# A change to a kernel

A Trainium2 kernel in Tile. Each change is traced through the code before it is run; then its result is given, and at the end why.

## The inputs

From the reference program:

~~~python
D_MODEL = 2048
BATCH = 1
SEQ = 256
DEPTH = 1
ROPE_THETA = 500000.0
NORM_EPS = 1e-6
BLOCK = 128
MAX_POS_OFFSET = 1024
MLA_HEADS = D_MODEL // 128
MLA_NOPE = 128
MLA_ROPE = 64
MLA_V = 128
MLA_QK = MLA_NOPE + MLA_ROPE
MLA_KV_RANK = D_MODEL // 4
MLA_WIDTH = MLA_HEADS * MLA_V
DIL_GROUPS = ((128, 1), (512, 4), (2048, 16))
DIL_N_GROUPS = 3
DIL_HEADS = D_MODEL // 256
DIL_HEAD_DIM = 128
DIL_ROT = DIL_HEAD_DIM // 4
DIL_WIDTH = DIL_HEADS * DIL_HEAD_DIM
DIL_QKV = 3 * DIL_N_GROUPS * DIL_WIDTH
IN_SIZES = (MLA_HEADS * MLA_QK, MLA_KV_RANK + MLA_ROPE, MLA_WIDTH, DIL_QKV, DIL_WIDTH, D_MODEL, D_MODEL)
IN_SPLITS = (3072, 3648, 5696, 14912, 15936, 17984)
IN_TOTAL = 20032
kernel_name = 'hybrid_mla_dilated_gated_block'
_drawn_inputs = setup_inputs
def setup_inputs(seed: int = 0) -> dict:
    key = jax.random.key(seed)
    ks = jax.random.split(key, 16)
    def nrm(k, shape, fan_in):
        return jax.random.normal(k, shape, jnp.float32) * (fan_in ** -0.5)
    x = jax.random.normal(ks[0], (BATCH, SEQ, D_MODEL), jnp.float32)
    c = jax.random.normal(ks[1], (BATCH, D_MODEL), jnp.float32)
    offset = jax.random.randint(ks[2], (BATCH, 1), 0, MAX_POS_OFFSET, dtype=jnp.int32)
    positions = jnp.arange(SEQ, dtype=jnp.int32)[None, :] + offset
    w_ada = nrm(ks[3], (DEPTH, D_MODEL, 3 * D_MODEL), D_MODEL)
    b_ada = 0.02 * jax.random.normal(ks[4], (DEPTH, 3 * D_MODEL), jnp.float32)
    g_pre = 1.0 + 0.02 * jax.random.normal(ks[5], (DEPTH, D_MODEL), jnp.float32)
    g_post = 1.0 + 0.02 * jax.random.normal(ks[6], (DEPTH, D_MODEL), jnp.float32)
    w_in = nrm(ks[7], (DEPTH, D_MODEL, IN_TOTAL), D_MODEL)
    g_kv = 1.0 + 0.02 * jax.random.normal(ks[8], (DEPTH, MLA_KV_RANK), jnp.float32)
    w_kv_b = nrm(ks[9], (DEPTH, MLA_KV_RANK, MLA_HEADS * (MLA_NOPE + MLA_V)), MLA_KV_RANK)
    w_mla_proj = nrm(ks[10], (DEPTH, MLA_WIDTH, D_MODEL), MLA_WIDTH)
    w_dil_proj = nrm(ks[11], (DEPTH, DIL_WIDTH, D_MODEL), DIL_WIDTH)
    w_o = nrm(ks[12], (DEPTH, D_MODEL, D_MODEL), D_MODEL)
    return {'x': x, 'c': c, 'positions': positions, 'w_ada': w_ada, 'b_ada': b_ada,
            'g_pre': g_pre, 'g_post': g_post, 'w_in': w_in, 'g_kv': g_kv, 'w_kv_b': w_kv_b,
            'w_mla_proj': w_mla_proj, 'w_dil_proj': w_dil_proj, 'w_o': w_o}
def setup_inputs(seed=0):
    import zlib
    import numpy as np
    out = dict(_drawn_inputs(seed))
    spreads = {}
    factors = {'g_pre': 3.903, 'g_post': 5.243, 'g_kv': 8.0}
    for name, (base, spread) in spreads.items():
        noise = np.random.default_rng([zlib.crc32(name.encode()), seed]).standard_normal(out[name].shape)
        drawn = base * np.exp(spread * noise) if base else spread * noise
        out[name] = __import__('jax').numpy.asarray(drawn.astype(out[name].dtype))
    for name, factor in factors.items():
        out[name] = (out[name] * factor).astype(out[name].dtype)
    return out
~~~

## The kernel

This version passes the check below.

~~~python
from contextlib import ExitStack
import numpy as np
import concourse.bass as bass
import concourse.tile as tile
from concourse import mybir
from concourse._compat import with_exitstack
F32 = mybir.dt.float32
F32R = mybir.dt.float32r
I32 = mybir.dt.int32
AF = mybir.ActivationFunctionType
ALU = mybir.AluOpType
P = 128
S = 256
D = 2048
KC = D // P
EPS = 1e-6
THETA = 500000.0
NEG = -1e30
C_KVA = 3072
C_ZMLA = 3648
C_QKV = 5696
C_ZDIL = 14912
C_GLM = 15936
C_GLD = 17984
SC_MLA = 192.0 ** -0.5
SC_DIL = 128.0 ** -0.5
UL = 4
UK = 2
RAW = UL * 512
HALF = UK * 512
RAW_BUFS = 4
W_BUFS = 4
LEAD = 2
FIN = 1
H_BUFS = 3
QK_BUFS = 4
U_BUFS = 25
PIECES = ((0, 4), (4, 4), (8, 4), (12, 4))
T_ID = 0
T_FRQ = T_ID + P
T_ZER = T_FRQ + 32
T_MD0 = T_ZER + P
T_MD1 = T_MD0 + 3 * P
T_END = T_MD1 + 3 * S
def constant_table():
    t = np.zeros((P, T_END), np.float32)
    t[:, T_ID:T_ID + P] = np.eye(P, dtype=np.float32)
    r = 64
    inv = np.float32(1.0) / (np.float32(THETA) ** (np.arange(0, r, 2, dtype=np.float32) / np.float32(r)))
    t[:, T_FRQ:T_FRQ + 32] = inv.astype(np.float32)[None, :]
    rel0 = np.arange(P)[:, None] - np.arange(P)[None, :]
    rel1 = P + np.arange(P)[:, None] - np.arange(S)[None, :]
    def masks(rel):
        causal = rel >= 0
        return [causal & (rel <= 128), causal & (rel % 4 == 0), causal & (rel % 16 == 0)]
    t[:, T_MD0:T_MD0 + 3 * P] = np.where(np.concatenate(masks(rel0), 1), 0.0, NEG)
    t[:, T_MD1:T_MD1 + 3 * S] = np.where(np.concatenate(masks(rel1), 1), 0.0, NEG)
    return t
@with_exitstack
def hybrid_block(ctx: ExitStack, tc: tile.TileContext, x, c, positions, w_ada, b_ada, g_pre, g_post,
                 w_in, g_kv, w_kv_b, w_mla_proj, w_dil_proj, w_o, table, out):
    nc = tc.nc
    V, A, T = nc.vector, nc.scalar, nc.tensor
    cp = ctx.enter_context(tc.tile_pool(name="cp", bufs=1))
    wp = ctx.enter_context(tc.tile_pool(name="wp", bufs=2))
    up = ctx.enter_context(tc.tile_pool(name="up", bufs=U_BUFS))
    sp = ctx.enter_context(tc.tile_pool(name="sp", bufs=2))
    ps = ctx.enter_context(tc.tile_pool(name="ps", bufs=1, space=bass.MemoryType.PSUM))
    def slot(shape, name, dt=F32):
        return up.tile(shape, dt, tag="u", name=name)
    def acc_tile(name):
        return ps.tile([P, 2, 512], F32, tag="acc", bufs=2, name=name)
    def tp_tile(shape, name):
        return ps.tile(shape, F32, tag="b", bufs=4, name=name)
    xr = x[0].rearrange("(t p) d -> p t d", p=P)
    xn = []
    rows = cp.tile([68, P], F32, tag="rows", name="rows")
    tid = cp.tile([P, T_ZER], F32, tag="tid", name="tid")
    msk = cp.tile([P, T_END - T_ZER], F32, tag="msk", name="msk")
    nc.scalar.dma_start(rows[0:16], c[0].rearrange("(r p) -> r p", p=P))
    nc.scalar.dma_start(tid, table[:, 0:T_ZER])
    nc.scalar.dma_start(rows[16:48], b_ada[0, 0:4096].rearrange("(r p) -> r p", p=P))
    nc.scalar.dma_start(rows[48:64], g_pre[0].rearrange("(r p) -> r p", p=P))
    nc.scalar.dma_start(rows[64:68], g_kv[0].rearrange("(r p) -> r p", p=P))
    ident = tid[:, 0:P]
    frq = tid[:, T_FRQ:T_FRQ + 32]
    ones = cp.tile([P, P], F32, tag="ones", name="ones")
    V.memset(ones, 1.0)
    A.activation(rows[0:16], rows[0:16], AF.Silu)
    cols = cp.tile([P, 68], F32, tag="cols", name="cols")
    pt = tp_tile([P, 68], "pt_cols")
    T.transpose(pt, rows, ident[0:68, 0:68])
    V.tensor_copy(cols, pt)
    ccol = cols[:, 0:16]
    bsh, bsc, gpre = cols[:, 16:32], cols[:, 32:48], cols[:, 48:64]
    gkv = cols[:, 64:68]
    def rsqrt_mean(dst, ssq, n, name, w=2):
        hv = cp.tile([P, w], F32, tag=f"{name}v", name=f"{name}v")
        a = cp.tile([P, w], F32, tag=f"{name}w", name=f"{name}w")
        V.tensor_scalar(hv, ssq, 0.5 / n, 0.5 * EPS, op0=ALU.mult, op1=ALU.add)
        V.tensor_scalar(dst.bitcast(I32), hv.bitcast(I32), -0.5, 1597463007.0 - 2.0 ** 22,
                        op0=ALU.mult, op1=ALU.add)
        for _ in range(3):
            for t in range(w):
                y = dst[:, t:t + 1]
                V.tensor_scalar(a[:, t:t + 1], hv[:, t:t + 1], y, y, op0=ALU.mult, op1=ALU.mult)
            for t in range(w):
                y = dst[:, t:t + 1]
                V.scalar_tensor_tensor(y, a[:, t:t + 1], 1.5, y, op0=ALU.subtract, op1=ALU.mult, reverse0=True)
    colmul = cp.tile([P, KC], F32, tag="colmul", name="colmul")
    colsh = cp.tile([P, KC], F32, tag="colsh", name="colsh")
    def ada_steps(pi):
        a, nk = PIECES[pi]
        n = nk * P
        kb = RAW // (2 * n)
        acc = slot([P, 2, n], f"ada{pi}")
        steps = []
        src = w_ada[0].rearrange("(k p) (j d) -> p k j d", p=P, d=D)
        flat = acc.rearrange("p j n -> p (j n)")
        def one(k0, kn):
            raw = wp.tile([P, RAW], F32, tag="raw", bufs=RAW_BUFS, name=f"raw_a{pi}_{k0}")
            v = raw[:, :kn * 2 * n].rearrange("p (k j n) -> p k j n", j=2, n=n)
            for k in range(kn):
                nc.sync.dma_start(v[:, k], src[:, k0 + k, 0:2, a * P:a * P + n])
            for k in range(kn):
                kk = k0 + k
                w = raw[:, k * 2 * n:(k + 1) * 2 * n]
                if kk == 0:
                    V.tensor_scalar(flat, w, ccol[:, kk:kk + 1], None, op0=ALU.mult)
                else:
                    V.scalar_tensor_tensor(flat, w, ccol[:, kk:kk + 1], flat, op0=ALU.mult, op1=ALU.add)
        for k0 in range(0, KC, kb):
            steps.append(lambda k0=k0: one(k0, min(kb, KC - k0)))
        def finish():
            pt = tp_tile([P, 2, nk], f"pt_ada{pi}")
            for j in range(2):
                for b in range(nk):
                    T.matmul(pt[:, j, b:b + 1], acc[:, j, b * P:(b + 1) * P], ones[:, 0:1],
                             start=True, stop=True)
            V.tensor_add(colsh[:, a:a + nk], pt[:, 0, :], bsh[:, a:a + nk])
            sc = sp.tile([P, 4], F32, tag="adasc", name=f"adasc{pi}")
            V.tensor_add(sc[:, :nk], pt[:, 1, :], bsc[:, a:a + nk])
            V.scalar_tensor_tensor(colmul[:, a:a + nk], sc[:, :nk], 1.0, gpre[:, a:a + nk],
                                   op0=ALU.add, op1=ALU.mult)
        return steps, finish
    hT_h = [None] * 4
    hT_l = [None] * 4
    def make_h(pi):
        a, nk = PIECES[pi]
        for k in range(a, a + nk):
            q, b = divmod(k, 4)
            if b == 0:
                hT_h[q] = slot([P, 4, S], f"hTh{q}", F32R)
                hT_l[q] = slot([P, 4, S], f"hTl{q}", F32R)
            h = sp.tile([P, S], F32, tag="h", bufs=H_BUFS, name=f"h{k}")
            A.activation(hT_h[q][:, b, :], xnT[q][:, b, :], AF.Identity, bias=colsh[:, k:k + 1],
                         scale=colmul[:, k:k + 1])
            V.tensor_scalar(h, xnT[q][:, b, :], colmul[:, k:k + 1], colsh[:, k:k + 1],
                            op0=ALU.mult, op1=ALU.add)
            V.tensor_tensor(hT_l[q][:, b, :], h, hT_h[q][:, b, :].bitcast(F32), ALU.subtract)
    class Opd:
        def __init__(self, hi, lo):
            self.hi, self.lo = hi, lo
        def get(self, part, k, t):
            return part[k // 4][:, k % 4, t * P:(t + 1) * P]
    hT = Opd(hT_h, hT_l)
    def load(w, k0, nk, c0, n, name):
        raw = wp.tile([P, RAW], F32, tag="raw", bufs=RAW_BUFS, name=f"raw_{name}")
        nc.sync.dma_start(raw[:, :nk * n].rearrange("p (k n) -> p k n", n=n),
                          w[k0 * P:(k0 + nk) * P, c0:c0 + n].rearrange("(k p) n -> p k n", p=P))
        return raw
    def split_w(raw, m, name):
        whi = wp.tile([P, HALF], F32R, tag="whi", bufs=W_BUFS, name=f"whi_{name}")
        wlo = wp.tile([P, HALF], F32R, tag="wlo", bufs=W_BUFS, name=f"wlo_{name}")
        A.copy(whi[:, :m], raw)
        V.tensor_tensor(wlo[:, :m], raw, whi[:, :m].bitcast(F32), ALU.subtract)
        return whi, wlo
    def load_split(w, k0, nk, c0, n, name):
        raw = load(w, k0, nk, c0, n, name)
        step = HALF // 512 if n > 256 else HALF // 256
        parts = []
        for k in range(0, nk, step):
            kn = min(step, nk - k)
            parts.append((k0 + k, kn) + split_w(raw[:, k * n:(k + kn) * n], kn * n, f"{name}_{k}"))
        return parts
    def multiply(acc, opd, whi, wlo, k0, nk, n, start, stop, ts=(0, 1)):
        for ph in range(3):
            wt = wlo if ph == 2 else whi
            part = opd.lo if ph == 1 else opd.hi
            for k in range(nk):
                for t in ts:
                    T.matmul(acc[:, t, :n], opd.get(part, k0 + k, t), wt[:, k * n:(k + 1) * n],
                             start=start and ph == 0 and k == 0, stop=stop and ph == 2 and k == nk - 1)
    def unit(acc, opd, w, k0, nk, c0, n, start, stop, name):
        for k, kn, whi, wlo in load_split(w, k0, nk, c0, n, name):
            multiply(acc, opd, whi, wlo, k, kn, n, start and k == k0, stop and k + kn == k0 + nk)
    def group(opd, w, nk, c0, n, name):
        acc = acc_tile(f"acc_{name}")
        for k0 in range(0, nk, UL):
            unit(acc, opd, w, k0, UL, c0, n, k0 == 0, k0 + UL == nk, f"{name}_{k0}")
        return acc
    win = w_in[0]
    for q in range(4):
        t = slot([P, 2, 512], f"xn{q}")
        nc.sync.dma_start(t, xr[:, :, q * 512:(q + 1) * 512])
        xn.append(t)
    ssx = cp.tile([P, 2, 4], F32, tag="ssx", name="ssx")
    for q in range(4):
        for t in range(2):
            j = sp.tile([P, 768], F32, tag="sm", name=f"junk_x{q}{t}")
            A.activation(j[:, 0:512], xn[q][:, t, :], AF.Square, accum_out=ssx[:, t, q:q + 1])
    ssq = cp.tile([P, 2], F32, tag="ssq", name="ssq")
    V.reduce_sum(ssq, ssx, axis=mybir.AxisListType.X)
    rstd = cp.tile([P, 2], F32, tag="rstd", name="rstd")
    rsqrt_mean(rstd, ssq, D, "rx")
    xnT = [None] * 4
    def make_xnT(q):
        for t in range(2):
            A.activation(xn[q][:, t, :], xn[q][:, t, :], AF.Copy, scale=rstd[:, t:t + 1])
        xnT[q] = slot([P, 4, S], f"xnT{q}")
        for hp in range(2):
            pt = tp_tile([P, 2, 2, P], f"pt_x{q}{hp}")
            for b in range(2):
                for t in range(2):
                    cc = (hp * 2 + b) * P
                    T.transpose(pt[:, b, t, :], xn[q][:, t, cc:cc + P], ident)
            A.copy(xnT[q][:, 2 * hp:2 * hp + 2, :], pt.rearrange("p b t n -> p b (t n)"))
    make_xnT(0)
    gacc = [None, None]
    gg = [None, None]
    def gate_sum(n, k0):
        if k0 == 0 and n % 2 == 0:
            gacc[n // 2] = slot([P, 2, 512], f"gacc{n}")
        acc = gacc[n // 2][:, n % 2, :]
        raw = wp.tile([P, RAW], F32, tag="raw", bufs=RAW_BUFS, name=f"raw_g{n}_{k0}")
        v = raw.rearrange("p (k n) -> p k n", n=512)
        col = 2 * D + n * 512
        nc.sync.dma_start(
            v, w_ada[0, k0 * P:(k0 + UL) * P, col:col + 512].rearrange("(k p) n -> p k n", p=P))
        for k in range(UL):
            kk = k0 + k
            if kk == 0:
                V.tensor_scalar(acc, v[:, k, :], ccol[:, kk:kk + 1], None, op0=ALU.mult)
            else:
                V.scalar_tensor_tensor(acc, v[:, k, :], ccol[:, kk:kk + 1], acc, op0=ALU.mult, op1=ALU.add)
    def gate_finish(m):
        gg[m] = slot([P, 2, 512], f"gg{m}")
        for src, w, op in ((b_ada[0:1, 2 * D:3 * D], 0, ALU.add), (g_post[0:1, :], 1, ALU.mult)):
            b = slot([P, 2, 512], f"bg{m}{w}")
            nc.scalar.dma_start(b.rearrange("p a n -> p (a n)"),
                                src[:, m * 1024:(m + 1) * 1024].to_broadcast([P, 1024]))
            if w == 0:
                for a in range(2):
                    pt = tp_tile([P, 512], f"pt_g{m}{a}")
                    T.matmul(pt, ones, gacc[m][:, a, :], start=True, stop=True)
                    V.tensor_add(gg[m][:, a, :], pt, b[:, a, :])
            else:
                V.tensor_mul(gg[m], gg[m], b)
    gate_todo = [(n, k0) for n in range(4) for k0 in range(0, KC, UL)]
    def gate_some(cnt):
        for _ in range(min(cnt, len(gate_todo))):
            gate_sum(*gate_todo.pop(0))
    cosD = cp.tile([P, 2, 4, 32], F32, tag="cosD", name="cosD")
    sinD = cp.tile([P, 2, 4, 32], F32, tag="sinD", name="sinD")
    cosM = cp.tile([P, 2, 2, 64], F32, tag="cosM", name="cosM")
    sinM = cp.tile([P, 2, 2, 64], F32, tag="sinM", name="sinM")
    def rotary_tables():
        nc.sync.dma_start(msk, table[:, T_ZER:T_END])
        posi = cp.tile([2, P], I32, tag="posi", name="posi")
        nc.sync.dma_start(posi, positions[0].rearrange("(r p) -> r p", p=P))
        posf = cp.tile([2, P], F32, tag="posf", name="posf")
        V.tensor_copy(posf, posi)
        pt = tp_tile([P, 2], "pt_pos")
        T.transpose(pt, posf, ident[0:2, 0:2])
        posc = cp.tile([P, 2], F32, tag="posc", name="posc")
        V.tensor_copy(posc, pt)
        ang = cp.tile([P, 2, 32], F32, tag="ang", name="ang")
        nr = cp.tile([P, 2, 32], F32, tag="nr", name="nr")
        sn = cp.tile([P, 2, 32], F32, tag="sn", name="sn")
        cs = cp.tile([P, 2, 32], F32, tag="cs", name="cs")
        for t in range(2):
            V.tensor_scalar(ang[:, t, :], frq, posc[:, t:t + 1], None, op0=ALU.mult)
        magic = 12582912.0
        V.tensor_scalar(nr, ang, float(1.0 / (2.0 * np.pi)), magic, op0=ALU.mult, op1=ALU.add)
        V.tensor_scalar(nr, nr, magic, None, op0=ALU.subtract)
        c1 = 6.28125
        c2 = float(np.round((2.0 * np.pi - c1) * 2 ** 19) / 2 ** 19)
        c3 = float(2.0 * np.pi - c1 - c2)
        for cc in (c1, c2, c3):
            V.scalar_tensor_tensor(ang, nr, -cc, ang, op0=ALU.mult, op1=ALU.add)
        V.tensor_scalar(ang, ang, 3.1415925, -3.1415925, op0=ALU.min, op1=ALU.max)
        A.activation(sn, ang, AF.Sin)
        A.activation(cs, ang, AF.Sin, scale=0.5)
        V.tensor_mul(cs, cs, cs)
        V.tensor_scalar(cs, cs, -2.0, 1.0, op0=ALU.mult, op1=ALU.add)
        for h in range(2):
            for d in range(2):
                V.tensor_copy(cosM[:, :, h, d * 32:(d + 1) * 32], cs)
                V.tensor_scalar(sinM[:, :, h, d * 32:(d + 1) * 32], sn, 2.0 * d - 1.0, None, op0=ALU.mult)
        cs2 = cs.rearrange("p t (i two) -> p t i two", two=2)[:, :, :, 0]
        sn2 = sn.rearrange("p t (i two) -> p t i two", two=2)[:, :, :, 0]
        for h in range(4):
            for d in range(2):
                V.tensor_copy(cosD[:, :, h, d * 16:(d + 1) * 16], cs2)
                V.tensor_scalar(sinD[:, :, h, d * 16:(d + 1) * 16], sn2, 2.0 * d - 1.0, None, op0=ALU.mult)
    def rope(dst, src, cos, sin, r, name):
        m = src.shape[1]
        hf = r // 2
        t1 = sp.tile([P, 256], F32, tag="rt1", bufs=1, name=f"rt1_{name}")[:, :m * r].rearrange("p (m r) -> p m r", r=r)
        t2 = sp.tile([P, 256], F32, tag="rt2", bufs=1, name=f"rt2_{name}")[:, :m * r].rearrange("p (m r) -> p m r", r=r)
        V.tensor_tensor(t1, src, cos, ALU.mult)
        V.tensor_tensor(t2[:, :, 0:hf], src[:, :, hf:r], sin[:, :, 0:hf], ALU.mult)
        V.tensor_tensor(t2[:, :, hf:r], src[:, :, 0:hf], sin[:, :, hf:r], ALU.mult)
        V.tensor_tensor(dst, t1, t2, ALU.add)
    cosDm = cosD.rearrange("p t h r -> p (t h) r")
    sinDm = sinD.rearrange("p t h r -> p (t h) r")
    cosMm = cosM.rearrange("p t h r -> p (t h) r")
    sinMm = sinM.rearrange("p t h r -> p (t h) r")
    def dil_rope(quad):
        for s in range(2):
            for g in range(3):
                v = dil[s, g, quad].rearrange("p t (h e) -> p (t h) e", e=P)[:, :, 0:32]
                rope(v, v, cosDm, sinDm, 32, f"d{s}{g}{quad}")
    def split(hi, lo, src):
        A.copy(hi, src)
        V.tensor_tensor(lo, src, hi.bitcast(F32), ALU.subtract)
    def transpose_split(src, hi, lo, name):
        for hp in range(2):
            pt = tp_tile([P, 2, 2, P], f"pt_{name}{hp}")
            for b in range(2):
                for t in range(2):
                    cc = (hp * 2 + b) * P
                    T.transpose(pt[:, b, t, :], src[:, t, cc:cc + P], ident)
            v = pt.rearrange("p b t n -> p b (t n)")
            split(hi[:, 2 * hp:2 * hp + 2, :], lo[:, 2 * hp:2 * hp + 2, :], v)
    def softmax(srcs, mask, n, scale, name):
        sm = sp.tile([P, 768], F32, tag="sm", name=f"sm_{name}")
        st = sp.tile([P, 4], F32, tag="st", bufs=4, name=f"st_{name}")
        c0, top = 0, -3e38
        for src in srcs:
            w = src.shape[-1]
            V.tensor_tensor_reduce(sm[:, c0:c0 + w], src, mask[:, c0:c0 + w], 1.0, top,
                                   op0=ALU.add, op1=ALU.max, accum_out=st[:, 0:1])
            c0, top = c0 + w, st[:, 0:1]
        V.tensor_scalar(st[:, 1:2], st[:, 0:1], -scale, None, op0=ALU.mult)
        A.activation(sm[:, :n], sm[:, :n], AF.Exp, bias=st[:, 1:2], scale=scale, accum_out=st[:, 2:3])
        V.reciprocal(st[:, 3:4], st[:, 2:3])
        return sm, st[:, 3:4]
    def probs_t(sm, nb, name):
        pT = sp.tile([P, 6, P], F32, tag="pT", name=f"pT_{name}")
        for b0 in range(0, nb, 3):
            pt = tp_tile([P, 3, P], f"pt_p{name}{b0}")
            for b in range(3):
                T.transpose(pt[:, b, :], sm[:, (b0 + b) * P:(b0 + b + 1) * P], ident)
            A.copy(pT[:, b0:b0 + 3, :], pt)
        return pT
    def qk_t(qs, ks, name):
        pt = tp_tile([P, 4, P], f"pt_qk{name}")
        for t in range(2):
            T.transpose(pt[:, t, :], qs[t], ident)
            T.transpose(pt[:, 2 + t, :], ks[t], ident)
        qk = sp.tile([P, 4, P], F32, tag="qk", bufs=QK_BUFS, name=f"qk{name}")
        A.copy(qk, pt)
        return qk.rearrange("p (a t) n -> p a (t n)", a=2)
    md0 = msk[:, P:4 * P]
    md1 = msk[:, 4 * P:4 * P + 3 * S]
    mm = [msk[:, P:2 * P], msk[:, 0:2 * P]]
    bbT_h, bbT_l = [None, None], [None, None]
    def dil_attention(quad):
        bb = slot([P, 2, 512], f"bb{quad}")
        for h in range(4):
            hs = slice(h * P, (h + 1) * P)
            nm = f"D{quad}{h}"
            qk = [qk_t([dil[0, g, quad][:, t, hs] for t in range(2)],
                       [dil[1, g, quad][:, t, hs] for t in range(2)], f"{nm}{g}") for g in range(3)]
            for t in range(2):
                nk = (t + 1) * P
                n = 3 * nk
                srcs = []
                for gs in ((0, 1, 2),) if t == 0 else ((0, 1), (2,)):
                    sc = tp_tile([P, len(gs) * nk], f"s_{nm}{t}{gs[0]}")
                    for i, g in enumerate(gs):
                        T.matmul(sc[:, i * nk:(i + 1) * nk], qk[g][:, 0, t * P:(t + 1) * P],
                                 qk[g][:, 1, 0:nk], start=True, stop=True)
                    srcs.append(sc)
                sm, rl = softmax(srcs, md1 if t else md0, n, SC_DIL, f"{nm}{t}")
                pT = probs_t(sm, n // P, f"{nm}{t}")
                nb = 3 * (t + 1)
                pv = tp_tile([P, P], f"pv_{nm}{t}")
                for b in range(nb):
                    g, kt = divmod(b, t + 1)
                    T.matmul(pv, pT[:, b, :], dil[2, g, quad][:, kt, hs],
                             start=b == 0, stop=b == nb - 1)
                V.scalar_tensor_tensor(bb[:, t, hs], pv, rl, zd[quad][:, t, hs],
                                       op0=ALU.mult, op1=ALU.mult)
        bbT_h[quad] = slot([P, 4, S], f"bbTh{quad}", F32R)
        bbT_l[quad] = slot([P, 4, S], f"bbTl{quad}", F32R)
        transpose_split(bb, bbT_h[quad], bbT_l[quad], f"bb{quad}")
    dil = {}
    def dil_col(s, g, quad):
        return C_QKV + s * 3072 + (g * 8 + quad * 4) * P
    head = []
    for s in range(3):
        for g in range(3):
            dil[s, g, 0] = slot([P, 2, 512], f"d{s}{g}0")
            head.append((f"d{s}{g}0", dil_col(s, g, 0), 512, [(dil[s, g, 0], 0, 512)]))
    zd = [slot([P, 2, 512], f"zd{i}") for i in range(2)]
    kva = slot([P, 2, 512], "kva")
    kpe = cp.tile([P, 2, 64], F32, tag="kpe", name="kpe")
    head.append(("zd0", C_ZDIL, 512, [(zd[0], 0, 512)]))
    head.append(("kva0", C_KVA, 256, [(kva[:, :, 0:256], 0, 256)]))
    head.append(("kva1", C_KVA + 256, 320, [(kva[:, :, 256:512], 0, 256), (kpe, 256, 320)]))
    head.append(("zd1", C_ZDIL + 512, 512, [(zd[1], 0, 512)]))
    steps, finish = ada_steps(0)
    for st in steps:
        st()
    finish()
    make_h(0)
    for pi, (a, nk) in enumerate(PIECES):
        last = pi + 1 == len(PIECES)
        steps, finish = ([], None) if last else ada_steps(pi + 1)
        done = 0
        for gi, (nm, c0, n, dst) in enumerate(head):
            if pi == 0 and gi in (2, 5, 8):
                make_xnT(gi // 3 + 1)
            acc = acc_tile(f"acc_{nm}_{pi}")
            for k0 in range(a, a + nk, UL):
                kn = min(UL, a + nk - k0)
                unit(acc, hT, win, k0, kn, c0, n, k0 == a, k0 + kn == a + nk, f"{nm}_{k0}")
            for d, lo, hi in dst:
                if pi == 0:
                    A.copy(d, acc[:, :, lo:hi])
                else:
                    V.tensor_add(d, d, acc[:, :, lo:hi])
            want = min(len(steps), -(-len(steps) * (gi + 1) // (len(head) - LEAD)))
            while done < want:
                steps[done]()
                done += 1
            if not last and gi == len(head) - 1 - FIN:
                finish()
                make_h(pi + 1)
            if last and gi == 1:
                rotary_tables()
            if last and nm == "zd0":
                A.activation(zd[0], zd[0], AF.Silu)
                dil_rope(0)
                dil_attention(0)
    A.activation(zd[1], zd[1], AF.Silu)
    for g in range(3):
        for s in range(3):
            nm = f"d{s}{g}1"
            acc = group(hT, win, KC, dil_col(s, g, 1), 512, nm)
            dil[s, g, 1] = slot([P, 2, 512], nm)
            A.copy(dil[s, g, 1], acc)
    dil_rope(1)
    dil_attention(1)
    ssk = cp.tile([P, 2], F32, tag="ssk", name="ssk")
    for t in range(2):
        j = sp.tile([P, 768], F32, tag="sm", name=f"junk_kv{t}")
        A.activation(j[:, 0:512], kva[:, t, 0:512], AF.Square, accum_out=ssk[:, t:t + 1])
    rk = cp.tile([P, 2], F32, tag="rk", name="rk")
    rsqrt_mean(rk, ssk, 512, "rk")
    for t in range(2):
        V.tensor_scalar(kva[:, t, 0:512], kva[:, t, 0:512], rk[:, t:t + 1], None, op0=ALU.mult)
    ckv_h = slot([P, 4, S], "ckvh", F32R)
    ckv_l = slot([P, 4, S], "ckvl", F32R)
    for k in range(4):
        pt = tp_tile([P, 2, P], f"pt_ckv{k}")
        for t in range(2):
            T.transpose(pt[:, t, :], kva[:, t, k * P:(k + 1) * P], ident)
        h = sp.tile([P, S], F32, tag="h", bufs=H_BUFS, name=f"ckv{k}")
        V.tensor_scalar(h, pt.rearrange("p t n -> p (t n)"), gkv[:, k:k + 1], None, op0=ALU.mult)
        split(ckv_h[:, k, :], ckv_l[:, k, :], h)
    ckv = Opd([ckv_h], [ckv_l])
    kp = cp.tile([P, 2, P], F32, tag="kp", name="kp")
    for t in range(2):
        v = kpe[:, t:t + 1, :]
        rope(kp[:, t:t + 1, 0:64], v, cosM[:, t, 0:1, :], sinM[:, t, 0:1, :], 64, f"kp{t}")
    V.tensor_copy(kp[:, :, 64:128], kp[:, :, 0:64])
    pt = tp_tile([P, 2, P], "pt_kp")
    for t in range(2):
        T.transpose(pt[:, t, :], kp[:, t, :], ident)
    kpT = cp.tile([P, 2, S], F32, tag="kpT", name="kpT")
    V.memset(kpT, 0.0)
    V.tensor_copy(kpT[0:64, 0, :], pt[0:64].rearrange("p t n -> p (t n)"))
    V.tensor_copy(kpT[64:128, 1, :], pt[64:128].rearrange("p t n -> p (t n)"))
    aT_h, aT_l = [None] * 4, [None] * 4
    wkv = w_kv_b[0]
    for f in range(4):
        acc = group(hT, win, KC, C_ZMLA + f * 512, 512, f"zm{f}")
        zm = slot([P, 2, 512], f"zm{f}")
        A.activation(zm, acc, AF.Silu)
        av = slot([P, 2, 512], f"av{f}")
        for pr in range(2):
            j = 2 * f + pr
            gate_some(KC // UL // 2)
            acc = group(hT, win, KC, j * 384, 384, f"mq{j}")
            mq = slot([P, 2, 384], f"mq{j}")
            A.copy(mq, acc[:, :, 0:384])
            acc = group(ckv, wkv, 4, j * 512, 512, f"kv{j}")
            kv = slot([P, 2, 512], f"kv{j}")
            A.copy(kv, acc)
            qp = sp.tile([P, 2, P], F32, tag="h", bufs=H_BUFS, name=f"qp{j}")
            rope(qp.rearrange("p t (h r) -> p (t h) r", r=64),
                 mq.rearrange("p t (h e) -> p (t h) e", e=192)[:, :, 128:192], cosMm, sinMm, 64, f"q{j}")
            pt = tp_tile([P, 2, P], f"pt_qp{j}")
            for t in range(2):
                T.transpose(pt[:, t, :], qp[:, t, :], ident)
            qpT = sp.tile([P, 2, P], F32, tag="h", bufs=H_BUFS, name=f"qpT{j}")
            V.tensor_copy(qpT, pt)
            for h in range(2):
                nm = f"M{j}{h}"
                qk = qk_t([mq[:, t, h * 192:h * 192 + P] for t in range(2)],
                          [kv[:, t, h * S:h * S + P] for t in range(2)], nm)
                sc = tp_tile([P, 3 * P], f"s_{nm}")
                for t in (1, 0):
                    nk = (t + 1) * P
                    o = 0 if t else S
                    T.matmul(sc[:, o:o + nk], qk[:, 0, t * P:(t + 1) * P], qk[:, 1, 0:nk],
                             start=True, stop=False)
                    T.matmul(sc[:, o:o + nk], qpT[:, t, :], kpT[:, h, 0:nk], start=False, stop=True)
                sm = sp.tile([P, 768], F32, tag="sm", name=f"sm_{nm}")
                st = sp.tile([P, 8], F32, tag="stm", bufs=4, name=f"st_{nm}")
                for t in (1, 0):
                    nk = (t + 1) * P
                    o = 0 if t else S
                    V.tensor_tensor_reduce(sm[:, o:o + nk], sc[:, o:o + nk], mm[t], 1.0, -3e38,
                                           op0=ALU.add, op1=ALU.max, accum_out=st[:, t:t + 1])
                V.tensor_scalar(st[:, 2:4], st[:, 0:2], -SC_MLA, None, op0=ALU.mult)
                for t in (1, 0):
                    nk = (t + 1) * P
                    o = 0 if t else S
                    A.activation(sm[:, o:o + nk], sm[:, o:o + nk], AF.Exp, bias=st[:, 2 + t:3 + t], scale=SC_MLA,
                                 accum_out=st[:, 4 + t:5 + t])
                V.reciprocal(st[:, 6:8], st[:, 4:6])
                pT = probs_t(sm, 3, nm)
                pv = tp_tile([P, 2, P], f"pv_{nm}")
                vs = [kv[:, t, h * S + P:(h + 1) * S] for t in range(2)]
                T.matmul(pv[:, 1, :], pT[:, 0, :], vs[0], start=True, stop=False)
                T.matmul(pv[:, 1, :], pT[:, 1, :], vs[1], start=False, stop=True)
                T.matmul(pv[:, 0, :], pT[:, 2, :], vs[0], start=True, stop=True)
                hs = slice((2 * pr + h) * P, (2 * pr + h + 1) * P)
                for t in range(2):
                    V.scalar_tensor_tensor(av[:, t, hs], pv[:, t, :], st[:, 6 + t:7 + t], zm[:, t, hs],
                                           op0=ALU.mult, op1=ALU.mult)
        aT_h[f] = slot([P, 4, S], f"aTh{f}", F32R)
        aT_l[f] = slot([P, 4, S], f"aTl{f}", F32R)
        transpose_split(av, aT_h[f], aT_l[f], f"av{f}")
    aT = Opd(aT_h, aT_l)
    bbT = Opd(bbT_h, bbT_l)
    part = []
    for n in range(4):
        acc = group(hT, win, KC, C_GLD + n * 512, 512, f"gd{n}")
        sg = slot([P, 2, 512], f"sgd{n}")
        A.activation(sg, acc, AF.Sigmoid)
        acc = group(bbT, w_dil_proj[0], 8, n * 512, 512, f"yd{n}")
        V.tensor_mul(sg, sg, acc)
        part.append(sg)
    sgm = []
    for n in range(4):
        acc = group(hT, win, KC, C_GLM + n * 512, 512, f"gm{n}")
        sg = slot([P, 2, 512], f"sgm{n}")
        A.activation(sg, acc, AF.Sigmoid)
        sgm.append(sg)
    mT_h, mT_l = [], []
    for n in range(4):
        acc = group(aT, w_mla_proj[0], KC, n * 512, 512, f"ym{n}")
        V.tensor_mul(sgm[n], sgm[n], acc)
        V.tensor_add(part[n], part[n], sgm[n])
        hi = slot([P, 4, S], f"mTh{n}", F32R)
        lo = slot([P, 4, S], f"mTl{n}", F32R)
        transpose_split(part[n], hi, lo, f"m{n}")
        mT_h.append(hi)
        mT_l.append(lo)
        if n < 2:
            gate_finish(n)
    mT = Opd(mT_h, mT_l)
    ssq_o = cp.tile([P, 2, 5], F32, tag="sso", name="sso")
    xre = []
    for n in range(4):
        t = slot([P, 2, 512], f"xre{n}")
        nc.scalar.dma_start(t, xr[:, :, n * 512:(n + 1) * 512])
        xre.append(t)
    ov = [slot([P, 2, 512], f"ov{n}") for n in range(4)]
    outr = out[0].rearrange("(t p) d -> p t d", p=P)
    blocks = [(0, 512), (512, 512), (1024, 512), (1536, 256), (1792, 256)]
    def out_block(i, t, acc):
        c0, n = blocks[i]
        m, o = divmod(c0, 512)
        j = sp.tile([P, 768], F32, tag="sm", name=f"junk_o{i}{t}")
        A.activation(j[:, 0:n], acc[:, t, :n], AF.Square, accum_out=ssq_o[:, t, i:i + 1])
        V.tensor_mul(ov[m][:, t, o:o + n], acc[:, t, :n], gg[m // 2][:, m % 2, o:o + n])
    for i, (c0, n) in enumerate(blocks[:-1]):
        acc = acc_tile(f"acc_o{i}")
        step = RAW // n
        for k0 in range(0, KC, step):
            unit(acc, mT, w_o[0], k0, step, c0, n, k0 == 0, k0 + step == KC, f"o{i}_{k0}")
        for t in range(2):
            out_block(i, t, acc)
    c0, n = blocks[-1]
    acc = acc_tile("acc_last")
    step = RAW // n
    tiles = []
    for k0 in range(0, KC, step):
        tiles += load_split(w_o[0], k0, step, c0, n, f"last_{k0}")
    for t in range(2):
        for k, kn, whi, wlo in tiles:
            multiply(acc, mT, whi, wlo, k, kn, n, k == 0, k + kn == KC, (t,))
        out_block(4, t, acc)
        sq = cp.tile([P, 1], F32, tag=f"sq{t}", name=f"sq{t}")
        V.reduce_sum(sq, ssq_o[:, t, :], axis=mybir.AxisListType.X)
        ro = cp.tile([P, 1], F32, tag=f"ro{t}", name=f"ro{t}")
        rsqrt_mean(ro, sq, D, f"ro{t}", 1)
        for m in range(4):
            V.scalar_tensor_tensor(xre[m][:, t, :], ov[m][:, t, :], ro, xre[m][:, t, :],
                                   op0=ALU.mult, op1=ALU.add)
            (nc.sync if m % 2 else nc.scalar).dma_start(outr[:, t, m * 512:(m + 1) * 512], xre[m][:, t, :])
_INS = ("x", "c", "positions", "w_ada", "b_ada", "g_pre", "g_post", "w_in", "g_kv", "w_kv_b",
        "w_mla_proj", "w_dil_proj", "w_o")
def kernel(**inputs):
    import concourse.bacc as bacc
    from concourse.bass_utils import run_bass_kernel_spmd
    nc = bacc.Bacc("TRN2", target_bir_lowering=False, num_devices=1)
    arrays, args = {}, []
    for name in _INS:
        a = np.ascontiguousarray(inputs[name])
        arrays[f"in_{name}"] = a
        args.append(nc.dram_tensor(f"in_{name}", a.shape, mybir.dt.from_np(a.dtype), kind="ExternalInput").ap())
    tab = constant_table()
    arrays["table"] = tab
    args.append(nc.dram_tensor("table", tab.shape, F32, kind="ExternalInput").ap())
    args.append(nc.dram_tensor("out", (1, S, D), F32, kind="ExternalOutput").ap())
    with tile.TileContext(nc) as tc:
        hybrid_block(tc, *args)
    r = run_bass_kernel_spmd(nc, [arrays], core_ids=[0])
    return r.results[0]["out"]
~~~

## The check

Each version is built for the chip and then run in the instruction-level simulator with its race detector on. The run must end, and the outputs must be finite and agree with the reference within bounds. A version can fail by a data race, a semaphore race, a deadlock, NaN or inf, wrong values, a read of memory that it has not written, or a refusal by the build. The simulator fills memory that was never written with NaN and refuses most reads of bytes that still belong to an earlier tile. Tile gives a tile its slot at its first write; tiles of one tag take their slots in the order in which the code first writes them, while other ready work may be reordered; a deadlock over slots is found when the kernel is built.

## Change 1, to the kernel above

~~~diff
--- before.py
+++ after.py
@@ -34,6 +34,7 @@
 FIN = 1
 H_BUFS = 3
 QK_BUFS = 4
+DIL_SPLIT = (1,)
 U_BUFS = 25
 PIECES = ((0, 4), (4, 4), (8, 4), (12, 4))
 T_ID = 0
@@ -354,14 +355,24 @@
                 T.transpose(pt[:, b, :], sm[:, (b0 + b) * P:(b0 + b + 1) * P], ident)
             A.copy(pT[:, b0:b0 + 3, :], pt)
         return pT
-    def qk_t(qs, ks, name):
+    def qk_t(qs, ks, name, parts=True):
         pt = tp_tile([P, 4, P], f"pt_qk{name}")
         for t in range(2):
             T.transpose(pt[:, t, :], qs[t], ident)
             T.transpose(pt[:, 2 + t, :], ks[t], ident)
-        qk = sp.tile([P, 4, P], F32, tag="qk", bufs=QK_BUFS, name=f"qk{name}")
-        A.copy(qk, pt)
-        return qk.rearrange("p (a t) n -> p a (t n)", a=2)
+        made = []
+        for i in range(2 if parts else 1):
+            made.append(sp.tile([P, 4, P], F32R if parts else F32, tag="qk", bufs=QK_BUFS, name=f"qk{i}{name}"))
+        if parts:
+            split(*made, pt)
+        else:
+            A.copy(made[0], pt)
+        return [m.rearrange("p (a t) n -> p a (t n)", a=2) for m in made]
+    def scores(dst, qk, t, nk, stop=True):
+        pairs = ((0, 0), (1, 0), (0, 1)) if len(qk) == 2 else ((0, 0),)
+        for i, (a, b) in enumerate(pairs):
+            T.matmul(dst, qk[a][:, 0, t * P:(t + 1) * P], qk[b][:, 1, 0:nk],
+                     start=i == 0, stop=stop and i + 1 == len(pairs))
     md0 = msk[:, P:4 * P]
     md1 = msk[:, 4 * P:4 * P + 3 * S]
     mm = [msk[:, P:2 * P], msk[:, 0:2 * P]]
@@ -372,7 +383,7 @@
             hs = slice(h * P, (h + 1) * P)
             nm = f"D{quad}{h}"
             qk = [qk_t([dil[0, g, quad][:, t, hs] for t in range(2)],
-                       [dil[1, g, quad][:, t, hs] for t in range(2)], f"{nm}{g}") for g in range(3)]
+                       [dil[1, g, quad][:, t, hs] for t in range(2)], f"{nm}{g}", quad in DIL_SPLIT) for g in range(3)]
             for t in range(2):
                 nk = (t + 1) * P
                 n = 3 * nk
@@ -380,8 +391,7 @@
                 for gs in ((0, 1, 2),) if t == 0 else ((0, 1), (2,)):
                     sc = tp_tile([P, len(gs) * nk], f"s_{nm}{t}{gs[0]}")
                     for i, g in enumerate(gs):
-                        T.matmul(sc[:, i * nk:(i + 1) * nk], qk[g][:, 0, t * P:(t + 1) * P],
-                                 qk[g][:, 1, 0:nk], start=True, stop=True)
+                        scores(sc[:, i * nk:(i + 1) * nk], qk[g], t, nk)
                     srcs.append(sc)
                 sm, rl = softmax(srcs, md1 if t else md0, n, SC_DIL, f"{nm}{t}")
                 pT = probs_t(sm, n // P, f"{nm}{t}")
@@ -480,12 +490,19 @@
     pt = tp_tile([P, 2, P], "pt_kp")
     for t in range(2):
         T.transpose(pt[:, t, :], kp[:, t, :], ident)
-    kpT = cp.tile([P, 2, S], F32, tag="kpT", name="kpT")
-    V.memset(kpT, 0.0)
-    V.tensor_copy(kpT[0:64, 0, :], pt[0:64].rearrange("p t n -> p (t n)"))
-    V.tensor_copy(kpT[64:128, 1, :], pt[64:128].rearrange("p t n -> p (t n)"))
+    kph = cp.tile([P, S], F32R, tag="kph", name="kph")
+    kpl = cp.tile([P, 2, S], F32R, tag="kpl", name="kpl")
+    kz = sp.tile([P, S], F32, tag="h", bufs=H_BUFS, name="kz")
+    V.memset(kz, 0.0)
+    flat = pt.rearrange("p t n -> p (t n)")
+    A.copy(kph, flat)
+    for h in range(2):
+        r, o = slice(h * 64, (h + 1) * 64), slice((1 - h) * 64, (2 - h) * 64)
+        V.tensor_tensor(kpl[r, h, :], flat[r], kph[r].bitcast(F32), ALU.subtract)
+        V.tensor_copy(kpl[o, h, :], kz[o])
     aT_h, aT_l = [None] * 4, [None] * 4
     wkv = w_kv_b[0]
+    mqs, mq_done = {}, 0
     for f in range(4):
         acc = group(hT, win, KC, C_ZMLA + f * 512, 512, f"zm{f}")
         zm = slot([P, 2, 512], f"zm{f}")
@@ -494,9 +511,15 @@
         for pr in range(2):
             j = 2 * f + pr
             gate_some(KC // UL // 2)
-            acc = group(hT, win, KC, j * 384, 384, f"mq{j}")
-            mq = slot([P, 2, 384], f"mq{j}")
-            A.copy(mq, acc[:, :, 0:384])
+            while mq_done < 384 * (j + 1):
+                acc = group(hT, win, KC, mq_done, 512, f"mq{mq_done // 512}")
+                for i in range(mq_done // 384, (mq_done + 511) // 384 + 1):
+                    lo, hi = max(mq_done, 384 * i), min(mq_done + 512, 384 * (i + 1))
+                    if lo == 384 * i:
+                        mqs[i] = slot([P, 2, 384], f"mq{i}")
+                    A.copy(mqs[i][:, :, lo - 384 * i:hi - 384 * i], acc[:, :, lo - mq_done:hi - mq_done])
+                mq_done += 512
+            mq = mqs[j]
             acc = group(ckv, wkv, 4, j * 512, 512, f"kv{j}")
             kv = slot([P, 2, 512], f"kv{j}")
             A.copy(kv, acc)
@@ -506,8 +529,12 @@
             pt = tp_tile([P, 2, P], f"pt_qp{j}")
             for t in range(2):
                 T.transpose(pt[:, t, :], qp[:, t, :], ident)
-            qpT = sp.tile([P, 2, P], F32, tag="h", bufs=H_BUFS, name=f"qpT{j}")
-            V.tensor_copy(qpT, pt)
+            qst = sp.tile([P, 2, S], F32R, tag="qst", name=f"qst{j}")
+            flat = pt.rearrange("p t n -> p (t n)")
+            for h in range(2):
+                r, o = slice(h * 64, (h + 1) * 64), slice((1 - h) * 64, (2 - h) * 64)
+                A.copy(qst[r, h, :], flat[r])
+                V.tensor_tensor(qst[o, h, :], flat[r], qst[r, h, :].bitcast(F32), ALU.subtract)
             for h in range(2):
                 nm = f"M{j}{h}"
                 qk = qk_t([mq[:, t, h * 192:h * 192 + P] for t in range(2)],
@@ -516,9 +543,10 @@
                 for t in (1, 0):
                     nk = (t + 1) * P
                     o = 0 if t else S
-                    T.matmul(sc[:, o:o + nk], qk[:, 0, t * P:(t + 1) * P], qk[:, 1, 0:nk],
-                             start=True, stop=False)
-                    T.matmul(sc[:, o:o + nk], qpT[:, t, :], kpT[:, h, 0:nk], start=False, stop=True)
+                    scores(sc[:, o:o + nk], qk, t, nk, False)
+                    qr = qst[:, h, t * P:(t + 1) * P]
+                    T.matmul(sc[:, o:o + nk], qr, kph[:, 0:nk], start=False, stop=False)
+                    T.matmul(sc[:, o:o + nk], qr, kpl[:, h, 0:nk], start=False, stop=True)
                 sm = sp.tile([P, 768], F32, tag="sm", name=f"sm_{nm}")
                 st = sp.tile([P, 8], F32, tag="stm", bufs=4, name=f"st_{nm}")
                 for t in (1, 0):
@@ -620,7 +648,7 @@
 def kernel(**inputs):
     import concourse.bacc as bacc
     from concourse.bass_utils import run_bass_kernel_spmd
-    nc = bacc.Bacc("TRN2", target_bir_lowering=False, num_devices=1)
+    nc = bacc.Bacc("TRN2", target_bir_lowering=False, num_devices=1, dynamic_dma_scratch_size=1024)
     arrays, args = {}, []
     for name in _INS:
         a = np.ascontiguousarray(inputs[name])
~~~

### Trace

**1. The hunks in order.**
- Constants: `DIL_SPLIT = (1,)` is added. `QK_BUFS = 4` and `U_BUFS = 25` stay.
- `qk_t`: makes one F32 tile, or two F32R tiles, of tag "qk", and returns a list. `scores` is new and issues one or three matmuls.
- `dil_attention`: passes `quad in DIL_SPLIT` and calls `scores`.
- `kpT` becomes `kph` (1024 B), `kpl` (2048 B) and a temporary `kz` of tag "h".
- The `mq` groups become 512-column blocks cut into `mqs[i]` of tag "u".
- `qpT` becomes `qst`, tag "qst", two buffers of 2048 B.
- MLA scores: `scores` plus two rope matmuls.
- `Bacc` gets `dynamic_dma_scratch_size=1024`.

**2. Is SBUF still large enough?**
- wp: raw 32768 + whi 16384 + wlo 16384 = 65536.
- up: 25 × 4096 = 102400.
- sp before the change, Tile's padding left out: h 3072, sm 6144, adasc 32, rt 2048, st 64, pT 6144, qk 8192, stm 128, total 25824.
- cp before the change: about 17088.
- The old total is about 210848, against about 208 KiB usable.
- The change adds 1024 + 4096 = 5120, giving about 215968.
- The Trainium skill's SBUF page gives 224 KiB active with 16 KiB kept for descriptor scratch. If the new argument is that scratch in bytes per partition, the limit becomes about 228352 and the sum fits. No DMA is issued from gpsimd, so nothing printed uses the descriptor ring. The argument's unit lies outside the printed code.

**3. Do the qk tiles fit their slots in quad 0?** `quad in DIL_SPLIT` is false for 0, so each `qk_t` makes one tile. Head 0 makes three for g = 0, 1, 2, and there are four slots. `scores` sees `len(qk) == 2` false and issues one matmul with start and stop both true, as before. Quad 0 runs.

**4. Do they fit in quad 1?** Now `parts` is true. `for i in range(2 if parts else 1)` makes qk0 and qk1 for each g, and `split(*made, pt)` writes hi with A and lo with V. The list `[qk_t(...) for g in range(3)]` therefore asks for six tiles in head 0:
- g0: qk0D100 in slot 0, qk1D100 in slot 1.
- g1: qk0D101 in slot 2, qk1D101 in slot 3.
- g2: qk0D102 needs a fifth slot, qk1D102 a sixth.

The tag has `bufs=QK_BUFS`, which is 4. Tiles of quad 0 precede them and can all be released, so they do not help or hurt.

**5. Can g0 or g1 be released before g2 is written?** A slot comes free only after the last reader. g0's tiles are read by `scores(sc[:, i * nk:(i + 1) * nk], qk[g], t, nk)` at t = 0 and again at t = 1. The t = 0 matmuls for g0 and g1 can run into s_D1000. The t = 1 matmuls write s_D1010, a "b" tile with four PSUM slots.

"b" tiles are first written in code order: pt_qk for g0, g1, g2, then s_D1000, then pt_p and pv of t = 0, and only then s_D1010. Reordering ready work cannot move s_D1010's first write ahead of pt_p's.

**6. Follow pt_p of t = 0.** `T.transpose(pt[:, b, :], sm[...], ident)` reads `sm` after the Exp. The Exp needs the reduce over `srcs`, and at t = 0 `gs` is `(0, 1, 2)`, so the one source holds all three groups. Its g = 2 columns come from matmuls that read qk0D102 and qk1D102, the tiles with no slot.

The cycle is: qk0D102's write waits for a release of g0 or g1. That release waits for the t = 1 matmuls into s_D1010. Those wait behind pt_p of t = 0, which waits for softmax t = 0. The softmax waits for the g = 2 scores, which wait for qk0D102. Nothing on this ring can be met first, and no other tile frees a "qk" slot. MLA's own qk tiles come later in the same tag.

**7. Could the pair share one tile or a smaller one?** No. `sp.tile([P, 4, P], ...)` is called once per i, each with its own name and both under tag "qk". Both are read: the pairs `(0, 0), (1, 0), (0, 1)` use `qk[0]` and `qk[1]`. Each is a whole slot of 2048 B.

**8. The MLA use of qk.** One head there takes two tiles, and four slots cover two heads. This place closes.

**9. The mq blocks.** `mq_done` runs as follows:
- j = 0: block 0–512, mq0 whole, mq1 columns 0–128.
- j = 1: 512–1024, mq1 128–384, mq2 0–256.
- j = 2: 1024–1536, mq2 finished, mq3 whole.
- j = 3: no block.
- j = 4, 5, 6: the same pattern, ending at 3072.

All columns are written before `mq = mqs[j]` is read.

Slots of "u" at j = 6: hT 8, bbT 4, ckv 2, aT 6, gacc 2, zm 1, mq6, mq7 come to 25, so kv6 is the 26th. It can still be served. j = 7 has no mq group, so acc_kv7 is the next "acc" tile and its matmuls, the last readers of ckv, do not need kv6. They free two slots. This is very tight, but no ring follows from the printed lines.

**10. Rope values.** `kph` holds rope K on both halves, because kp was duplicated. `qst` holds q hi on rows r and q lo on rows o. The product with `kph` gives hi·hi + lo·hi. `kpl` has k lo on r and zeros on o, giving hi·lo. Both halves of both tiles are written before they are read. The V subtract takes one PSUM input and one SBUF input, in line with the PSUM page's limit of one PSUM tensor input. Operands start at partitions 0 or 64.

**11. Accumulation in `sc`.** The t = 1 group runs five matmuls, from start to stop, on columns 0–256. Only then does the t = 0 group start on 256–384. The PSUM page says `first_mm` clears bits across the bank, not data, and the finished group adds nothing afterwards. The three matmuls of a dilated group are likewise complete before the next group starts.

**12. Weighing.** Values, operands and memory hold up on the printed lines, and the "u" count is tight but has a way out. The qk ring in quad 1 holds on every schedule: six tiles must live together in four slots, and the readers that would free them come behind a softmax that needs the missing two. The forecast is a deadlock over slots, reported when the kernel is built.

Verdict before the run: it deadlocks (chance of passing: 4 in 100).

### Result

The version deadlocked.

~~~text
DeadlockException: Deadlock detected!
Tile qk0D102_4063 (needed by I-4065, InstTensorCopy from kernel.py::326) is waiting for a slot of tag 'qk' of pool 'sp' (bufs=4); all of that tag's slots are held by qk0D100_4045, qk0D101_4054, qk1D100_4046, qk1D101_4055.
Tile raw_mq1_0_4939 (needed by I-4940, InstDMACopy from kernel.py::170) is waiting for a slot of tag 'raw' of pool 'wp' (bufs=4); all of that tag's slots are held by raw_g0_0_4641, raw_g0_12_4932, raw_g0_4_4647, raw_g0_8_4926.
If the tiles on a line above must be live at the same time, raise bufs= for their tag or give some of them another tag.
  line 661, in kernel: with tile.TileContext(nc) as tc:
~~~

## Trying a fix

Steps 4 to 6 found this fault: `qk0D102` waits while `qk0D100`, `qk1D100`, `qk0D101` and `qk1D101` hold all four `qk` slots. The `raw_mq1_0` line is likely its knock-on. Quad 1 needs six slots, so `QK_BUFS` must supply six without removing its split.

~~~diff
--- before.py
+++ after.py
@@ -34,5 +34,5 @@
 FIN = 1
 H_BUFS = 3
-QK_BUFS = 4
+QK_BUFS = 6
 DIL_SPLIT = (1,)
 U_BUFS = 25
~~~

Six slots hold all three pairs, so both score passes of a quad 1 head can run and release them for the next head. Two more slots cost 4096 B, raising the total to about 220064 B, under about 228352 B if the scratch argument counts bytes per partition. The wait of `kv6` for a `u` slot, which needs the `acc_kv7` matmuls to free `ckv`, is the other risk. A pass is likely. Chance of passing: 86 in 100.

The patched version passed the check.

The pass confirms that six slots cure the slot deadlock and that the build accepts the added space; the patched version was not run on a chip. The kv6 wait named in the forecast does not stop the build. Quad 1 keeps its split scores, and the price is 4096 bytes per partition. A separate tag for the low parts, with three slots beside three for the high parts, would serve as well.

## Why change 1 failed

The rule is that tiles of one tag take their slots in the order of their first writes, and that a slot comes free only after its tile's last reader. It comes from the stated slot order and the code. Before the change `qk_t` made one tile per group, so the three of a head fitted in four slots and both score passes could run.

On a chip. The build stops while the instructions are being ordered, so no program exists and nothing reaches a chip.

The trace in hindsight. Steps 4 to 6 decided it and hold. The recount gives about 210848 bytes before and about 215968 after, and 25 "u" tiles before kv6. Step 2 rested on the unit of `dynamic_dma_scratch_size`, which is not printed; the patched version passed with 4096 bytes more, about 220064 by the trace's total, so space is settled for the check. That pass also settles the doubt of step 9 over kv6, and in the simulator the values of steps 10 and 11. The trace did not foresee the waiting raw_mq1_0, likely a consequence: the gate sums write gacc0, a "u" tile whose first write comes behind that of the blocked bb1.

To carry over. When a helper begins to return two tiles of one tag where it returned one, count all tiles that a list of its calls keeps live, and check whether their last readers come behind work that needs the tiles still waiting for a slot.
